# A change to a kernel

A Trainium2 kernel in raw Bass. Each change is traced through the code before it is run; then its result is given, and at the end why.

## The inputs

From the reference program:

~~~python
D_MODEL = 1024
BATCH = 1
SEQ = 1024
DEPTH = 2
DEC_BATCH = 8
DEC_SEQ = 4
PAST_LEN = 256
PAGE_SIZE = 128
N_A_LAYERS = DEPTH // 2
N_B_LAYERS = DEPTH - N_A_LAYERS
D_RNN = D_MODEL
N_LRU_BLOCKS = 8
LRU_BLOCK = D_RNN // N_LRU_BLOCKS
LRU_C = 8.0
CONV_A_WIDTH = 4
N_HEADS = 16
HEAD_DIM = D_MODEL // N_HEADS
D_FF = 3 * D_MODEL
CONV_F_WIDTH = 3
Q_BLOCK = 128
FORGET_BIAS_OFFSET = 3.0
RMS_EPS = 1e-6
kernel_name = "yoco_hawk_fox_convffn_step"
~~~

The reference program's inputs, by name, type and shape:

~~~text
x_prompt: float32 [1, 1024, 1024]
x_sample: float32 [8, 4, 1024]
cache_k: float32 [20, 128, 16, 64]
cache_v: float32 [20, 128, 16, 64]
cache_logf: float32 [20, 128, 16]
state_lru_h: float32 [1, 8, 1024]
state_lru_conv: float32 [1, 8, 3, 1024]
state_ffn_conv: float32 [2, 8, 2, 3072]
page_table: int32 [8, 2]
norm_a_g: float32 [1, 1024]
w_a_in: float32 [1, 1024, 2048]
conv_a_w: float32 [1, 4, 1024]
conv_a_b: float32 [1, 1024]
w_a_gate: float32 [1, 8, 128, 256]
b_a_gate: float32 [1, 8, 256]
lru_lambda: float32 [1, 1024]
w_a_out: float32 [1, 1024, 1024]
norm_f_g: float32 [2, 1024]
w_f_in: float32 [2, 1024, 6144]
conv_f_w: float32 [2, 3, 3072]
conv_f_b: float32 [2, 3072]
w_f_out: float32 [2, 3072, 1024]
norm_kv_g: float32 [1024]
w_kv: float32 [1024, 2064]
b_forget: float32 [16]
norm_b_g: float32 [1, 1024]
w_q: float32 [1, 1024, 1024]
w_o: float32 [1, 1024, 1024]
norm_out_g: float32 [1024]
~~~

## The kernel

This version passes the check below. Parts that the changes do not touch are left out, as marked.

~~~python
from contextlib import ExitStack
import numpy as np
import concourse.bass as bass
from concourse import mybir
F32 = mybir.dt.float32
F32R = mybir.dt.float32r
BF16 = mybir.dt.bfloat16
I32 = mybir.dt.int32
ALU = mybir.AluOpType
ACT = mybir.ActivationFunctionType
P = 128
D = 1024
KT = D // P
SEQ = 1024
DB, DS = 8, 4
NS = DB * DS
T = SEQ + NS
CH = T // 3
TAIL = SEQ - 2 * CH
NH, HD = 16, 64
NHP = NH // 2
PAST, PAGE = 256, 128
# ... lines 23 to 25 left out
FSTEPS = DF // P // FT
FJ = 2 * FT + KT
NQB = SEQ // P
WA, WF = 4, 3
EPS = 1e-6
NEG = -3.0e38
SCALE = HD ** -0.5
DK = PAST + NS
B_CONSTS = 6 + DB * NPG
UNITS = 1 + 2 * NQB
J_REC, J_BR, J_AOUT, J_F0 = 0, KT, 2 * KT, 3 * KT
J_FG = J_F0 + FSTEPS * FJ
J_QKV = J_FG + 1
J_O = J_QKV + 3 * NHP
J_F1 = J_O + KT
J_END = J_F1 + FSTEPS * FJ
# ... lines 42 to 48 stand in the diff
        base = (nc.sbuf_base + 31) // 32 * 32
        end = [base]
        def at(name, shape, dt, offset):
            return nc.alloc_sbuf_tensor_at(name, shape, dt, offset=offset)
        def region(floats):
            o = end[0]
            end[0] = o + (floats * 4 + 31) // 32 * 32
            assert end[0] <= nc.sbuf_usable_end, (end[0], nc.sbuf_usable_end)
            return o
        def sem(name):
            return ctx.enter_context(nc.semaphore(name))
        X = at("X", [P, KT, T], F32, region(KT * T))
        XH = at("XH", [P, KT, T], F32R, region(KT * T))
        XL = at("XL", [P, KT, T], F32R, region(KT * T))
        o_y = region(2 * KT * T)
        end_y = o_y + 8 * KT * T
        YH = at("YH", [P, KT, T], F32R, o_y)
        YL = at("YL", [P, KT, T], F32R, o_y + 4 * KT * T)
# ... lines 67 to 74 left out
        ident = at("ident", [P, P], F32, region(P))
# ... lines 76 to 90 left out
        XCH = at("XCH", [P, T], F32R, o); o += 4 * T
# ... lines 92 to 118 left out
        QS = at("QS", [P, T], F32, o); o += 4 * T
        KS = at("KS", [P, T], F32, o); o += 4 * T
        VS = at("VS", [P, T], F32, o); o += 4 * T
# ... lines 122 to 125 left out
        VH = at("VH", [P, NQB, P], F32R, o); o += 4 * SEQ
        VL = at("VL", [P, NQB, P], F32R, o); o += 4 * SEQ
        SB = at("SB", [P, 2, SEQ], F32, o); o += 8 * SEQ
        o_p = o
        PTH = at("PTH", [P, 2, SEQ], F32R, o); o += 8 * SEQ
        PTL = at("PTL", [P, 2, SEQ], F32R, o); o += 8 * SEQ
        NF = at("NF", [P, SEQ], F32, o); o += 4 * SEQ
        DFc = at("DFc", [P, DK], F32, o); o += 4 * DK
        SEL = at("SEL", [P, 2 * NS], F32, o); o += 8 * NS
        QD = at("QD", [P, DB, 2, DS], F32, o); o += 8 * NS
# ... lines 136 to 138 left out
        QX = QXd[:, :, :].rearrange("p a b -> p (a b)")[:, 0:2 * NS * DB].rearrange("p (b c) -> p b c", b=DB)
        DM = at("DM", [2 * NS, DK], F32, o_c + 4 * 576)
        VN = at("VN", [NS, P], F32, o_p + 12 * SEQ)
        PTD = at("PTD", [P, 3 * 2 * NS], F32, o_p + 12 * SEQ + 4 * 256)
        C0 = at("C0", [P, DK], F32, o_p)
        C1 = at("C1", [P, DK], F32, o_p + 4 * DK)
        CN = at("CN", [NS, DK], F32, o_p + 8 * DK)
        LP = at("LP", [P, NPG, DB, NH], F32, o_p + 12 * DK)
        LNX = at("LNX", [NS, DB, NH], F32, o_p + 12 * DK + 4 * 256)
        ON16 = at("ON16", [NH, SEQ], F32, o_p + 12 * DK + 4 * 384)
        maskF = at("maskF", [P, P], F32, o_p + 12 * DK + 4 * (384 + SEQ))
        o_t = o_c + 4 * 864
        nmax = at("nmax", [P, UNITS], F32, o_t)
        lsum = at("lsum", [P, UNITS], F32, o_t + 4 * 32)
        linv = at("linv", [P, UNITS], F32, o_t + 4 * 64)
        bfg = at("bfg", [NH, 1], F32, o_t + 4 * 96)
        identB = at("identB", [P, P], BF16, o_t + 4 * 128)
        maskB = at("maskB", [P, P], BF16, o_t + 4 * 192)
        psum = ctx.enter_context(nc.psum_tensor("psum", [P, 8, 512], F32))
        def acc(slot):
            return psum[:, 3 * slot:3 * slot + 3, 0:CH]
# ... lines 160 to 165 stand in the diff
        w_gained, w_hi, w_ready = sem("w_gained"), sem("w_hi"), sem("w_ready")
        job_done, acc_read = sem("job_done"), sem("acc_read")
        x_hi, x_lo, sq_done, sq_sum = sem("x_hi"), sem("x_lo"), sem("sq_done"), sem("sq_sum")
        ms_done, sqrt_done, rstd_ready = sem("ms_done"), sem("sqrt_done"), sem("rstd_ready")
        gw_hi, gw_lo, lam_step = sem("gw_hi"), sem("gw_lo"), sem("lam_step")
        a_pad, a_win, a_rows, a_conv = sem("a_pad"), sem("a_win"), sem("a_rows"), sem("a_conv")
        xc_done, xc_hi, xc_lo = sem("xc_done"), sem("xc_hi"), sem("xc_lo")
        gate_mm, gate_rd = sem("gate_mm"), sem("gate_rd")
        tanh_done, a0_done, m_done, mm2_done = sem("tanh_done"), sem("a0_done"), sem("m_done"), sem("mm2_done")
        a_done, root_done, ix_done, b_done = sem("a_done"), sem("root_done"), sem("ix_done"), sem("b_done")
        scan_done, hs_done, h_dec = sem("scan_done"), sem("hs_done"), sem("h_dec")
        br_gelu, y_done, y_hi, y_lo = sem("br_gelu"), sem("y_done"), sem("y_hi"), sem("y_lo")
        a_out = sem("a_out")
        f_pad, f_par, f_win, f_rows = sem("f_pad"), sem("f_par"), sem("f_win"), sem("f_rows")
        f_c1, f_c2, f_c3, f_gelu = sem("f_c1"), sem("f_c2"), sem("f_c3"), sem("f_gelu")
        h_done, h_hi, h_lo, f_out = sem("h_done"), sem("h_hi"), sem("h_lo"), sem("f_out")
        b_const, fg_one, fg_step, fg_act = sem("b_const"), sem("fg_one"), sem("fg_step"), sem("fg_act")
        lf_ready, lf_out, nf_out = sem("lf_ready"), sem("lf_out"), sem("nf_out")
        lnt, lnx, df_mm, df_rd, qx_zero = sem("lnt"), sem("lnx"), sem("df_mm"), sem("df_rd"), sem("qx_zero")
        nf_ld, sel_ld, mask_ready = sem("nf_ld"), sem("sel_ld"), sem("mask_ready")
        logits_seen, probs_seen = sem("logits_seen"), sem("probs_seen")
        cc_ld = [sem(f"cc_ld{b}") for b in range(DB)]
# ... lines 188 to 193 stand in the diff
        yo_done, y_out = sem("yo_done"), sem("y_out")
        def wait(eng, s, v):
            if not isinstance(v, int) or v > 0:
                eng.wait_ge(s, v)
        def wait_apart(eng, s, v, seen):
            eng.wait_ge(s, v)
            if not isinstance(v, int):
                eng.sem_inc(seen, 1)
        def fixed(first, per, step):
            return (first + per * step, 0, 0) if isinstance(step, int) else (first, per, step)
        def shape_of(J):
            for f in (J_F0, J_F1):
# ... lines 206 to 209 left out
            return KT * P, J_QKV <= J < J_O
        def load_weights(sp, src, first, per=0, step=0):
            first, per, step = fixed(first, per, step)
            J, par, (n, _) = first + per * step, first % 2, shape_of(first)
            wait(sp, w_ready, J - 1)
            sp.dma_start(WR[:, par, 0:n], src).then_inc(raw_ld[par], 16)
        def hi_weights(act, first, per=0, step=0):
            first, per, step = fixed(first, per, step)
            if first >= J_END:
                return
            J, par, (n, gained) = first + per * step, first % 2, shape_of(first)
            if gained:
                act.wait_ge(w_gained, J - J_FG + 1)
            else:
                act.wait_ge(raw_ld[par], 16 * (first // 2 + 1 + per // 2 * step))
            wait(act, job_done, J - 1)
            nc.scalar.activation(WH[:, par, 0:n], WR[:, par, 0:n], ACT.Copy).then_inc(w_hi, 1)
        def lo_weights(dve, first, per=0, step=0):
            first, per, step = fixed(first, per, step)
            if first >= J_END:
# ... lines 230 to 232 left out
            nc.vector.tensor_tensor(WL[:, par, 0:n], WR[:, par, 0:n], WH[:, par, 0:n].bitcast(F32),
                                    ALU.subtract).then_inc(w_ready, 1)
        def k_step(k, slot, wslot, xh, xl, nk, m=P):
            wh = WH[:, wslot, k * m:(k + 1) * m]
            wl = WL[:, wslot, k * m:(k + 1) * m]
            for w, x, part in ((wh, xh, 0), (wh, xl, 1), (wl, xh, 2)):
                for c in range(3):
                    mm = nc.tensor.matmul(psum[0:m, 3 * slot + c, 0:CH], w, x[:, k, c * CH:(c + 1) * CH],
# ... lines 241 to 243 left out
        def job(pe, first, per, step, xh, xl, nk=KT, before_k=None, after_k=None, m=P):
            J, par = first + per * step, first % 2
            pe.wait_ge(w_ready, J + 1)
            wait(pe, acc_read, J - 1)
            for k in range(nk):
                if before_k:
                    before_k(k)
                mm = k_step(k, par, par, xh, xl, nk, m)
                if k == nk - 1:
                    mm.then_inc(job_done, 1)
                if after_k:
                    after_k(k)
        def square_to(d):
            return RS[:, :] if d == 0 else U[:, d % 2, :]
        def split_hi(act, p, d, ready, value, gain=None, split=True):
            act.wait_ge(ready, value)
            if split and gain is None:
                nc.scalar.activation(XH[:, d, :], X[:, d, :], ACT.Copy).then_inc(x_hi, 1)
            elif split:
                nc.scalar.activation(XH[:, d, :], X[:, d, :], ACT.Identity,
                                     scale=gains[:, gain, d:d + 1]).then_inc(x_hi, 1)
            if d >= 3:
                act.wait_ge(sq_sum, 7 * p + d - 2)
            nc.scalar.activation(square_to(d), X[:, d, :], ACT.Square).then_inc(sq_done, 1)
# ... lines 268 to 315 left out
        def scaled(dve, slot, out):
            return nc.vector.tensor_tensor(thirds(out), acc(slot), thirds(RS[:, :]), ALU.mult)
# ... lines 318 to 323 left out
        def _(sp):
# ... lines 325 to 351 left out
            def ffn(L, step):
                first, fs = (J_F0, J_F1)[L], L * FSTEPS + step
# ... lines 354 to 399 left out
            def pair(c, t):
                hp, u0, last = c + 2 * t, UNITS * c + 2 * UNITS * t, c == NHP - 1
# ... lines 402 to 495 left out
        def _(act):
# ... lines 497 to 517 left out
            def decay(n):
                act.wait_ge(gate_rd, 6 * (n + 1))
                act.wait_ge(lam_step, 5)
                nc.scalar.activation(TM[:, n % 2, :], GR[:, n % 2, :], ACT.Tanh,
                                     scale=clam[:, n, 1:2]).then_inc(tanh_done, 1)
                nc.scalar.activation(GR[:, n % 2, :], GR[:, n % 2, :], ACT.Exp,
                                     scale=clam[:, n, 0:1]).then_inc(a0_done, 1)
            def coefficients(n):
# ... lines 526 to 531 left out
                nc.scalar.activation(GR[:, n % 2, :], GR[:, n % 2, :], ACT.Sqrt,
                                     scale=-1.0).then_inc(root_done, 1)
# ... lines 534 to 536 left out
            for w in range(1, J_F0 + 1):
# ... lines 538 to 548 left out
                if w - 1 < KT:
                    n = w - 1
                    act.wait_ge(xc_done, 2 * (n + 1))
                    wait(act, gate_mm, 3 * n)
                    nc.scalar.activation(XCH[:, :], XC[:, n % 2, 0:T], ACT.Copy).then_inc(xc_hi, 1)
# ... lines 554 to 561 left out
            def conv_rows(f):
                nc.scalar.activation(windows(GB[:, :], WF - 1 + SEQ, DS + WF - 1)[:, :, 0:WF - 1],
                                     fst[:, f, :, :], ACT.Copy).then_inc(f_win, 1)
            def ffn(L, step, last):
                first = (J_F0, J_F1)[L]
                act.wait_ge(f_par, 32 * (L * FSTEPS + step + 1))
                conv_rows(0)
                for j in range(FJ):
# ... lines 570 to 572 left out
                    if j < 2 * FT and j % 2 == 0:
# ... lines 574 to 576 left out
                        if f == 0:
                            wait(act, f_out, 32 * (L * FSTEPS + step))
                        nc.scalar.activation(fop[:, f, :], GB[:, SEQ:SEQ + WF - 1], ACT.Copy).then_inc(f_rows, 1)
                        nc.scalar.activation(fos[:, f, :, :],
                                             windows(GB[:, :], WF - 1 + SEQ, DS + WF - 1)[:, :, DS:],
                                             ACT.Copy).then_inc(f_rows, 1)
                        if f + 1 < FT:
                            conv_rows(f + 1)
                    elif j < 2 * FT:
                        act.wait_ge(h_done, F + 1)
                        nc.scalar.activation(FYH[:, f, :], U[:, f % 2, :], ACT.Copy).then_inc(h_hi, 1)
# ... lines 588 to 590 left out
            def ffn_layer(L):
                act.wait_ge(job_done, (J_F0, J_F1)[L])
# ... lines 593 to 605 left out
            def pair(c, t):
                hp, u0 = c + 2 * t, UNITS * c + 2 * UNITS * t
                def jq(r):
                    return J_QKV + 3 * c + r, 6, t
                wait(act, qk_done, u0)
                act.wait_ge(acc_read, J_QKV + 3 * c + 2 + 6 * t)
                nc.scalar.activation(QH[:, :], QS[:, 0:SEQ], ACT.Copy).then_inc(q_hi, 1)
                nc.scalar.activation(KH[:, :], KS[:, 0:SEQ], ACT.Copy).then_inc(k_hi, 1)
                wait(act, pv_done, u0)
                act.wait_ge(v_t, 1 + 2 * c + 4 * t)
                nc.scalar.activation(VH[:, :, :].rearrange("p a b -> p (a b)"), T_ps[:, 0:SEQ],
                                     ACT.Copy).then_inc(v_hi, 1)
                act.wait_ge(v_t, 2 + 2 * c + 4 * t)
                nc.scalar.activation(VN[:, :], O_ps[0:NS, 0:P], ACT.Copy).then_inc(vn_rd, 1)
                if c < NHP - 1:
                    hi_weights(act, *jq(4))
                for v in range(UNITS + 2):
                    if v < UNITS:
                        rows, n = (2 * NS, DK) if v == 0 else (P, P * (UNIT_OF[v][1] + 1))
                        act.wait_ge(s_read, u0 + v + 1)
                        nc.scalar.activation(SB[0:rows, v % 2, 0:n], SB[0:rows, v % 2, 0:n], ACT.Exp,
                                             bias=nmax[0:rows, v:v + 1], scale=-1.0,
                                             accum_out=lsum[0:rows, v:v + 1]).then_inc(e_done, 1)
                    if v == 1:
                        act.wait_ge(t_done, u0 + v)
                        nc.scalar.activation(PTD[:, 0:4 * NS], T_ps[:, 0:4 * NS], ACT.Copy)
                        nc.scalar.activation(PTD[0:NS, 4 * NS:6 * NS], T_ps[0:NS, 4 * NS:6 * NS],
                                             ACT.Copy).then_inc(pt_hi, 1)
                    elif 2 <= v <= UNITS:
                        n = P * (UNIT_OF[v - 1][1] + 1)
                        act.wait_ge(t_done, u0 + v)
                        act.wait_ge(pv_done, u0 + max(v - 2, 1))
                        nc.scalar.activation(PTH[:, (v - 1) % 2, 0:n], T_ps[:, 0:n],
                                             ACT.Copy).then_inc(pt_hi, 1)
                    if v >= 2:
                        act.wait_ge(pv_done, u0 + v - 1)
                        if v == 2:
                            for h in range(2):
                                rows = slice(HD * h, HD * (h + 1))
                                o_d = O_ps[rows, 0:2 * NS].rearrange("p (b h j) -> p b h j", h=2, j=DS)
                                last_ = nc.scalar.activation(
                                    X[rows, hp, SEQ:T].rearrange("p (b j) -> p b j", j=DS),
                                    o_d[:, :, h, :], ACT.Copy)
# ... lines 649 to 656 stand in the diff
                        hi_weights(act, *jq(6))
            over_pairs(act, pair)
            hi_weights(act, J_O + 1)
# ... lines 660 to 667 stand in the diff
            root(act, 3)
            ffn_layer(1)
            root(act, 4)
        @block.tensor
        def _(pe):
            def stream_ready(p):
                return lambda k: pe.wait_ge(x_lo, KT * p + k + 1)
            def gate_chunk(n, c):
                if c == 0:
                    pe.wait_ge(xc_lo, n + 1)
                    if n == 0:
                        pe.wait_ge(gw_lo, 1)
                        pe.wait_ge(sqrt_done, 3)
                wait(pe, gate_rd, 2 * (3 * n + c))
                cols = slice(c * CH, (c + 1) * CH)
                for g in range(2):
                    wh, wl = GWH[:, n, g * P:(g + 1) * P], GWL[:, n, g * P:(g + 1) * P]
                    nc.tensor.matmul(psum[:, 6 + g, 0:CH], wh, XCH[:, cols], start=True, stop=False)
                    nc.tensor.matmul(psum[:, 6 + g, 0:CH], wh, XCL[:, cols], start=False, stop=False)
                    mm = nc.tensor.matmul(psum[:, 6 + g, 0:CH], wl, XCH[:, cols], start=False, stop=True)
                mm.then_inc(gate_mm, 1)
            for J in range(J_F0):
                if J < J_AOUT:
                    n = J - 2
                    job(pe, J, 0, 0, XH, XL, before_k=stream_ready(0) if J == 0 else None,
# ... lines 693 to 696 left out
                else:
                    job(pe, J, 0, 0, YH, YL,
                        before_k=(lambda k: pe.wait_ge(y_lo, k + 1)) if J == J_AOUT else None)
            def ffn(L, step, head=False):
                first = (J_F0, J_F1)[L]
                for j in range(2 * FT):
                    job(pe, first + j, FJ, step, XH, XL,
                        before_k=stream_ready(1 + 2 * L) if head and j == 0 else None)
                    if head and j == 0:
                        mean_square(pe, 1 + 2 * L)
                for d in range(KT):
                    hidden = (lambda k: pe.wait_ge(h_lo, L * FSTEPS * FT + k + 1 + FT * step)) if d == 0 else None
                    job(pe, first + 2 * FT + d, FJ, step, FYH, FYL, nk=FT, before_k=hidden)
# ... lines 710 to 715 left out
            job(pe, J_FG, 0, 0, XH, XL, before_k=stream_ready(2), m=NH)
            mean_square(pe, 2)
            job(pe, J_QKV, 0, 0, XH, XL)
            job(pe, J_QKV + 1, 0, 0, XH, XL)
            pe.wait_ge(lf_ready, 1)
            pe.wait_ge(sqrt_done, 9)
            nc.tensor.transpose(O_ps[0:NS, 0:NH], VS[0:NH, SEQ:T], ident[0:NH, 0:NH]).then_inc(lnt, 1)
            job(pe, J_QKV + 2, 0, 0, XH, XL)
            pe.wait_ge(acc_read, J_QKV + 3)
            pe.wait_ge(b_const, 16 * B_CONSTS)
            pe.wait_ge(lnx, 1)
            nc.tensor.matmul(S_ps[:, 0:DK], LP[:, 0, :, :].rearrange("p b h -> p (b h)"), C0[:, :],
                             start=True, stop=False)
            nc.tensor.matmul(S_ps[:, 0:DK], LP[:, 1, :, :].rearrange("p b h -> p (b h)"), C1[:, :],
# ... lines 730 to 735 stand in the diff
                def project():
                    if not steps:
                        return
                    r, k = steps.pop(0)
                    first = J_QKV + 3 * (c + 1) + r
                    if k == 0:
                        pe.wait_ge(w_ready, first + 1 + 6 * t)
                        pe.wait_ge(acc_read, first + 6 * t)
                    mm = k_step(k, 0, first % 2, XH, XL, KT)
                    if k == KT - 1:
                        mm.then_inc(job_done, 1)
                def values():
                    pe.wait_ge(acc_read, J_QKV + 3 * c + 3 + 6 * t)
                    wait(pe, pt_lo, (UNITS - 1) * (c + 2 * t))
                    wait(pe, o_read, u0)
                    for kb in range(NQB):
                        mm = nc.tensor.transpose(T_ps[:, P * kb:P * (kb + 1)], VS[:, P * kb:P * (kb + 1)],
                                                 ident[:, :])
                    mm.then_inc(v_t, 1)
                    nc.tensor.transpose(O_ps[0:NS, 0:P], VS[:, SEQ:T], ident[:, :]).then_inc(v_t, 1)
                def logits(v):
                    if v > 0 or c > 0:
                        pe.wait_ge(s_read, u0 + v)
                    if v == 0:
# ... lines 760 to 762 left out
                        nc.tensor.matmul(S_ps[0:2 * NS, 0:DK], SEL[:, :], DFc[:, :], start=True, stop=False,
                                         skip_group_check=True)
                        for b in range(DB):
                            pe.wait_ge(cc_ld[b], 32 * (2 * c + 1) + 128 * t)
                            nc.tensor.matmul(S_ps[0:2 * NS, 0:PAST], QX[:, b, :], CC[:, b, :],
                                             start=False, stop=False, skip_group_check=True)
                        nc.tensor.matmul(S_ps[0:2 * NS, PAST:DK], QD[:, :, :, :].rearrange("p b h j -> p (b h j)"),
                                         KS[:, SEQ:T], start=False, stop=True,
# ... lines 771 to 773 left out
                        pe.wait_ge(mask_ready, 2)
                        pe.wait_ge(q_lo, c + 1 + 2 * t)
                        pe.wait_ge(k_lo, c + 1 + 2 * t)
                    h, i = UNIT_OF[v]
                    rows, q, n = slice(HD * h, HD * (h + 1)), slice(P * i, P * (i + 1)), P * (i + 1)
                    for a in range(0, n, 512):
                        b = min(a + 512, n)
                        for x, y, part in ((QH, KH, 0), (QH, KL, 1), (QL, KH, 2)):
                            nc.tensor.matmul(S_ps[:, a:b], x[rows, q], y[rows, a:b], start=(part == 0),
                                             stop=False, skip_group_check=True)
                    nc.tensor.matmul(S_ps[:, n - P:n], identB[:, :], maskB[:, :], start=False, stop=True,
                                     skip_group_check=True).then_inc(qk_done, 1)
# ... lines 786 to 792 stand in the diff
                                                ident[0:2 * NS, 0:2 * NS])
                        nc.tensor.transpose(T_ps[0:NS, 4 * NS:6 * NS], SB[0:2 * NS, 0, PAST:DK],
                                            ident[0:2 * NS, 0:2 * NS]).then_inc(t_done, 1)
                        return
                    if v == 1:
# ... lines 798 to 804 stand in the diff
                    mm.then_inc(t_done, 1)
                def product(v):
                    if v == 0:
                        pe.wait_ge(pt_hi, u0 + 1)
                        pe.wait_ge(vn_rd, c + 1 + 2 * t)
                        nc.tensor.matmul(O_ps[:, 0:2 * NS], VN[:, :], PTD[0:NS, 4 * NS:6 * NS],
                                         start=True, stop=False, skip_group_check=True)
                        for b in range(DB):
                            pe.wait_ge(cc_ld[b], 32 * (2 * c + 2) + 128 * t)
                            for g in range(NPG):
                                cols = slice(2 * NS * g + 2 * DS * b, 2 * NS * g + 2 * DS * (b + 1))
                                mm = nc.tensor.matmul(O_ps[:, 2 * DS * b:2 * DS * (b + 1)],
                                                      CC[:, b, PAGE * g:PAGE * (g + 1)], PTD[:, cols],
                                                      start=False, stop=(b == DB - 1 and g == NPG - 1),
                                                      skip_group_check=True)
                        mm.then_inc(pv_done, 1)
                        return
                    h, i = UNIT_OF[v]
                    pe.wait_ge(pt_lo, (UNITS - 1) * c + v + 2 * (UNITS - 1) * t)
                    pe.wait_ge(o_read, u0 + v)
# ... lines 825 to 832 stand in the diff
                for v in range(UNITS + 2):
                    if v == 0:
                        for _ in range(KSTEPS[0]):
                            project()
                    if v < UNITS:
                        logits(v)
                    if v > 0:
                        for _ in range(KSTEPS[v]):
                            project()
                    if 1 <= v <= UNITS:
                        turn(v - 1)
# ... lines 844 to 851 stand in the diff
        def _(dve):
            for d in range(KT):
                split_lo(dve, 0, d, gain=0)
                if d < 2:
                    lo_weights(dve, d)
            dve.wait_ge(const_ld, 80)
            nc.vector.scalar_tensor_tensor(clam[:, :, 0], apar[:, :, 7], -1.0, apar[:, :, 7],
                                           ALU.mult, ALU.min).then_inc(lam_step, 1)
            inverse(dve, 0)
            dve.wait_ge(lam_step, 3)
            nc.vector.scalar_tensor_tensor(clam[:, :, 1], apar[:, :, 7], 0.0, clam[:, :, 0],
                                           ALU.min, ALU.subtract).then_inc(lam_step, 1)
            dve.wait_ge(lam_step, 4)
            nc.vector.tensor_scalar(clam[:, :, 0], clam[:, :, 1], 8.0, None, ALU.mult)
            nc.vector.tensor_scalar(clam[:, :, 1], clam[:, :, 1], -4.0, None, ALU.mult).then_inc(lam_step, 1)
            dve.wait_ge(gw_hi, 1)
            nc.vector.tensor_tensor(GWL[:, :, :], GWR[:, :, :], GWH[:, :, :].bitcast(F32),
                                    ALU.subtract).then_inc(gw_lo, 1)
            def tail_b(n):
                dve.wait_ge(root_done, n + 1)
                dve.wait_ge(ix_done, n + 1)
                nc.vector.tensor_tensor(bS[:, n, :, 1:], GI[:, n % 2, SEQ:T].rearrange("p (b r) -> p b r", r=DS),
                                        GR[:, n % 2, SEQ:T].rearrange("p (b r) -> p b r", r=DS),
                                        ALU.mult).then_inc(b_done, 1)
                nc.vector.tensor_tensor(GI[:, n % 2, 0:SEQ], GI[:, n % 2, 0:SEQ], GR[:, n % 2, 0:SEQ],
                                        ALU.mult).then_inc(b_done, 1)
                dve.wait_ge(b_done, 2 * (n + 1))
                dve.wait_ge(a_done, 2 * (n + 1))
                nc.vector.tensor_tensor_scan(X[:, n, 0:SEQ], TM[:, n % 2, 0:SEQ], GI[:, n % 2, 0:SEQ], 0.0,
                                             ALU.mult, ALU.add).then_inc(scan_done, 1)
            def branch_y(n):
                dve.wait_ge(br_gelu, n + 1)
                nc.vector.tensor_tensor(U[:, n % 2, :], U[:, n % 2, :], X[:, n, :], ALU.mult).then_inc(y_done, 1)
            def branch_lo(n):
                dve.wait_ge(y_hi, n + 1)
                nc.vector.tensor_tensor(YL[:, n, :], U[:, n % 2, :], YH[:, n, :].bitcast(F32),
                                        ALU.subtract).then_inc(y_lo, 1)
            for w in range(1, J_F0 + 1):
                J, n3 = w - 1, w - 3
                if 0 <= n3 < KT:
                    dve.wait_ge(tanh_done, n3 + 1)
                    dve.wait_ge(a0_done, n3 + 1)
                    nc.vector.scalar_tensor_tensor(TM[:, n3 % 2, :], GR[:, n3 % 2, :], 1.0, TM[:, n3 % 2, :],
                                                   ALU.add, ALU.mult).then_inc(m_done, 1)
                dve.wait_ge(job_done, J + 1)
                if J < J_BR:
                    if J >= 2:
                        dve.wait_ge(a_rows, 2 * (J - 1))
                    scaled_in(dve, J % 2, RB[:, J % 2, :], WA - 1, DS + WA - 1).then_inc(acc_read, 1)
                elif J < J_AOUT:
                    n = J - J_BR
                    wait(dve, y_lo, n - 1)
                    scaled(dve, J % 2, U[:, n % 2, :]).then_inc(acc_read, 1)
                else:
                    d = J - J_AOUT
                    dve.wait_ge(x_ld[d], 32)
                    nc.vector.tensor_tensor(thirds(X[:, d, :]), acc(J % 2), thirds(X[:, d, :]),
                                            ALU.add).then_inc(acc_read, 1)
                lo_weights(dve, J + 2)
                if 0 <= n3 < KT:
                    dve.wait_ge(m_done, n3 + 1)
                    nc.vector.scalar_tensor_tensor(GR[:, n3 % 2, :], TM[:, n3 % 2, :], 2.0, TM[:, n3 % 2, :],
                                                   ALU.subtract, ALU.mult).then_inc(mm2_done, 1)
                if J < J_BR:
# ... lines 916 to 921 left out
                    dve.wait_ge(acc_read, J + 1)
                    nc.vector.tensor_scalar(XC[:, b, 0:CW], RB[:, b, 3:RW], apar[:, J, 3:4], apar[:, J, 4:5],
                                            ALU.mult, ALU.add).then_inc(a_conv, 1)
                    for s in (2, 1):
                        dve.wait_ge(a_conv, 3 * J + 3 - s)
                        nc.vector.scalar_tensor_tensor(XC[:, b, 0:CW], RB[:, b, s:s + CW], apar[:, J, s:s + 1],
                                                       XC[:, b, 0:CW], ALU.mult, ALU.add).then_inc(a_conv, 1)
                    dve.wait_ge(a_conv, 3 * J + 3)
                    nc.vector.scalar_tensor_tensor(XC[:, b, 0:SEQ], RB[:, b, 0:SEQ], apar[:, J, 0:1],
                                                   XC[:, b, 0:SEQ], ALU.mult, ALU.add).then_inc(xc_done, 1)
                    nc.vector.scalar_tensor_tensor(
# ... lines 933 to 935 left out
                        ALU.mult, ALU.add).then_inc(xc_done, 1)
                if 0 <= n3 < KT:
                    tail_b(n3)
                if J < J_BR:
                    dve.wait_ge(xc_hi, J + 1)
                    nc.vector.tensor_tensor(XCL[:, :], XC[:, J % 2, 0:T], XCH[:, :].bitcast(F32),
                                            ALU.subtract).then_inc(xc_lo, 1)
                if w == 10:
                    dve.wait_ge(b_done, 2 * KT)
                    dve.wait_ge(a_done, 2 * KT)
                    nc.vector.tensor_tensor_scan(hS[:, :, :, :].rearrange("p n b r -> p (n b r)"),
                                                 aS[:, :, :, :].rearrange("p n b r -> p (n b r)"),
                                                 bS[:, :, :, :].rearrange("p n b r -> p (n b r)"), 0.0,
                                                 ALU.mult, ALU.add).then_inc(hs_done, 1)
# ... lines 950 to 966 left out
            def ffn(L, step, last):
                first = (J_F0, J_F1)[L]
# ... lines 969 to 972 left out
                for j in range(FJ):
# ... lines 974 to 976 left out
                    if j < 2 * FT and j % 2 == 0:
# ... lines 978 to 986 left out
                        nc.vector.tensor_scalar(CB[:, c, 0:FW], GB[:, 2:GW], fpar[:, f, 2:3], fpar[:, f, 3:4],
                                                ALU.mult, ALU.add).then_inc(f_c1, 1)
                        dve.wait_ge(f_c1, F + 1)
                        nc.vector.scalar_tensor_tensor(CB[:, c, 0:FW], GB[:, 1:1 + FW], fpar[:, f, 1:2],
                                                       CB[:, c, 0:FW], ALU.mult, ALU.add).then_inc(f_c2, 1)
                        dve.wait_ge(f_c2, F + 1)
                        nc.vector.scalar_tensor_tensor(CB[:, c, 0:SEQ], GB[:, 0:SEQ], fpar[:, f, 0:1],
                                                       CB[:, c, 0:SEQ], ALU.mult, ALU.add).then_inc(f_c3, 1)
                        nc.vector.scalar_tensor_tensor(
# ... lines 996 to 998 left out
                            ALU.mult, ALU.add).then_inc(f_c3, 1)
                    elif j < 2 * FT:
                        wait(dve, h_lo, F - 1)
                        scaled(dve, slot, U[:, f % 2, :]).then_inc(acc_read, 1)
                        lo_weights(dve, first + j + 2, FJ, step)
                        dve.wait_ge(f_gelu, F + 1)
                        dve.wait_ge(acc_read, J + 1)
                        nc.vector.tensor_tensor(U[:, f % 2, :], U[:, f % 2, :], CB[:, f % 2, 0:T],
                                                ALU.mult).then_inc(h_done, 1)
                        if f == FT - 1:
                            hidden_lo(f)
                    else:
                        d = j - 2 * FT
                        nc.vector.tensor_tensor(thirds(X[:, d, :]), acc(slot), thirds(X[:, d, :]),
                                                ALU.add).then_inc(acc_read, 1)
# ... lines 1014 to 1023 left out
            dve.wait_ge(job_done, J_FG + 1)
            zf, lf = KS[0:NH, :], VS[0:NH, :]
            nc.vector.tensor_tensor(thirds(zf), psum[0:NH, 0:3, 0:CH], thirds(RS[0:NH, :]),
                                    ALU.mult).then_inc(acc_read, 1)
            dve.wait_ge(acc_read, J_FG + 1)
# ... lines 1029 to 1031 left out
            nc.vector.scalar_tensor_tensor(lf, zf, -1.0, zf, ALU.mult, ALU.min).then_inc(fg_step, 1)
            dve.wait_ge(fg_act, 2)
            nc.vector.scalar_tensor_tensor(lf, zf, 0.0, lf, ALU.min, ALU.subtract).then_inc(lf_ready, 1)
            dve.wait_ge(lf_ready, 1)
            dve.wait_ge(fg_one, 1)
            nc.vector.tensor_tensor_scan(KS[0:NH, 0:SEQ], ON16[:, :], lf[:, 0:SEQ], 0.0,
                                         ALU.mult, ALU.add).then_inc(fg_step, 1)
            dve.wait_ge(fg_step, 3)
            nc.vector.tensor_scalar(KS[0:NH, 0:SEQ], KS[0:NH, 0:SEQ], -1.0 / SCALE, None,
                                    ALU.mult).then_inc(fg_step, 1)
            dve.wait_ge(job_done, J_QKV + 1)
            scaled(dve, J_QKV % 2, QS[:, :]).then_inc(acc_read, 1)
# ... lines 1044 to 1047 left out
            dve.wait_ge(job_done, J_QKV + 2)
            dve.wait_ge(nf_out, 16)
            scaled(dve, (J_QKV + 1) % 2, KS[:, :]).then_inc(acc_read, 1)
            lo_weights(dve, J_FG + 4)
            dve.wait_ge(lnt, 1)
            nc.vector.tensor_copy(LNX[:, :, :], O_ps[0:NS, 0:NH].unsqueeze(1).to_broadcast([NS, DB, NH])
                                  ).then_inc(lnx, 1)
            def v_in(c, t):
                dve.wait_ge(job_done, J_QKV + 3 * c + 3 + 6 * t)
                wait(dve, v_t, 2 * c + 4 * t)
                wait(dve, v_out, 16 * c + 32 * t)
                scaled(dve, (J_QKV + 2) % 2 if c == 0 else 0, VS[:, :]).then_inc(acc_read, 1)
# ... lines 1060 to 1062 left out
            nc.vector.tensor_copy(DFc[:, :], S_ps[:, 0:DK]).then_inc(df_rd, 1)
            dve.wait_ge(qx_zero, 2)
            dve.wait_ge(f_out, 32 * FSTEPS)
            def pair(c, t):
                hp, u0 = c + 2 * t, UNITS * c + 2 * UNITS * t
# ... lines 1068 to 1070 left out
                nc.vector.tensor_tensor(QL[:, :], QS[:, 0:SEQ], QH[:, :].bitcast(F32), ALU.subtract
                                        ).then_inc(q_lo, 1)
                for h in range(2):
                    rows = slice(HD * h, HD * (h + 1))
                    q = QS[rows, SEQ:T].rearrange("p (b j) -> p b j", j=DS)
                    nc.vector.tensor_copy(QXd[rows, :, DS * h:DS * (h + 1)], q).then_inc(qd_done, 1)
                    nc.vector.tensor_copy(QD[rows, :, h, :], q).then_inc(qd_done, 1)
                dve.wait_ge(k_hi, c + 1 + 2 * t)
                nc.vector.tensor_tensor(KL[:, :], KS[:, 0:SEQ], KH[:, :].bitcast(F32), ALU.subtract
                                        ).then_inc(k_lo, 1)
                dve.wait_ge(v_hi, c + 1 + 2 * t)
                nc.vector.tensor_tensor(VL[:, :, :].rearrange("p a b -> p (a b)"), T_ps[:, 0:SEQ],
                                        VH[:, :, :].rearrange("p a b -> p (a b)").bitcast(F32), ALU.subtract
                                        ).then_inc(v_lo, 1)
                if c < NHP - 1:
                    lo_weights(dve, J_QKV + 3 * c + 4, 6, t)
                for v in range(UNITS + 1):
                    if v < UNITS:
                        rows, n = (2 * NS, DK) if v == 0 else (P, P * (UNIT_OF[v][1] + 1))
                        wait(dve, t_done, u0 + max(v - 1, 0))
                        if v in (1, 1 + NQB):
                            dve.wait_ge(nf_ld, 16 * (2 * c + 1 + (v > 1)) + 64 * t)
                        wait_apart(dve, qk_done, u0 + v + 1, logits_seen)
                        nc.vector.tensor_tensor_reduce(
# ... lines 1095 to 1127 stand in the diff
                nc.vector.tensor_tensor(thirds(X[:, d, :]), acc((J_O + d) % 2), thirds(XH[:, d, :].bitcast(F32)),
                                        ALU.add).then_inc(acc_read, 1)
                lo_weights(dve, J_O + d + 2)
                dve.wait_ge(acc_read, J_O + d + 1)
                nc.vector.tensor_tensor(X[:, d, :], X[:, d, :], XL[:, d, :].bitcast(F32),
                                        ALU.add).then_inc(res_done, 1)
                if d > 0:
                    split_lo(dve, 3, d - 1, gain=4)
            split_lo(dve, 3, KT - 1, gain=4)
            inverse(dve, 3)
            ffn_layer(1)
            inverse(dve, 4)
            for d in range(KT):
                nc.vector.scalar_tensor_tensor(X[:, d, :], X[:, d, :], gains[:, 5, d:d + 1], RS[:, :],
                                               ALU.mult, ALU.mult).then_inc(yo_done, 1)
def over_pairs(eng, pair):
    pair(0, 0)
    with eng.Fori(0, (NHP - 4) // 2) as t:
        pair(1, t)
        pair(2, t)
    for c in range(NHP - 3, NHP):
        pair(c, 0)
def _constants():
    keys, t = np.arange(PAST), np.arange(PAGE)
    first = np.where(t[:, None] <= keys[None, :], -1.0 / SCALE, 0.0)
    second = np.where(t[:, None] + PAGE <= keys[None, :], -1.0 / SCALE, 0.0)
    new = np.full((PAGE, NS), -1.0 / SCALE)
    b, j = np.arange(NS) // DS, np.arange(NS) % DS
    own = (b[:, None] == b[None, :]) & (j[:, None] <= j[None, :])
    cn = np.concatenate([np.zeros((NS, PAST)), np.where(own, -1.0 / SCALE, 0.0)], axis=1)
    rb, rj = np.arange(2 * NS) // (2 * DS), np.arange(2 * NS) % DS
    seen = (rb[:, None] == b[None, :]) & (j[None, :] <= rj[:, None])
    dm = np.concatenate([np.zeros((2 * NS, PAST)), np.where(seen, 0.0, NEG)], axis=1)
    row = np.arange(P)
    rh = np.arange(2 * NS) // DS % 2
# ... lines 1163 to 1179 left out
def kernel(x_prompt, x_sample, cache_k, cache_v, cache_logf, state_lru_h, state_lru_conv, state_ffn_conv,
# ... lines 1181 to 1234 left out
    def rows(y):
# ... lines 1236 to 1249 left out
~~~

## The check

Each version is built for the chip and then run in the instruction-level simulator with its race detector on. The run must end, and the outputs must be finite and agree with the reference within bounds. A version can fail by a data race, a semaphore race, a deadlock, NaN or inf, wrong values, a read of memory that it has not written, or a refusal by the build. The simulator fills memory that was never written with NaN and refuses most reads of bytes that still belong to an earlier tile.

## Change 1, to the kernel above

~~~diff
--- before.py
+++ after.py
@@ -42,7 +42,6 @@
 BLOCKS = [7, 0, 6, 1, 5, 2, 4, 3]
 UNIT_OF = [None] + [(h, i) for h in range(2) for i in BLOCKS]
 KSTEPS = [3] + [1] * 16 + [3, 2]
-SLOT_OF_JOB_END = {5: 0, 13: 1, 18: 2}
 def hybrid_step_kernel(nc, ins, outs):
     ctx = ExitStack()
     with ctx:
@@ -160,6 +159,9 @@
         S_ps = psum[:, 3:5, :].rearrange("p a b -> p (a b)")
         T_ps = psum[:, 5:7, :].rearrange("p a b -> p (a b)")
         O_ps = psum[:, 7, :]
+        def turned(d):
+            first = 6 if d % 2 == 0 else 0
+            return psum[:, first:first + 2, :].rearrange("p a b -> p (a b)")
         gain_ld, ones_ld, const_ld, gw_ld = sem("gain_ld"), sem("ones_ld"), sem("const_ld"), sem("gw_ld")
         x_ld = [sem(f"x_ld{n}") for n in range(KT)]
         raw_ld = [sem("raw_ld0"), sem("raw_ld1")]
@@ -188,6 +190,7 @@
         q_hi, q_lo, k_hi, k_lo, qd_done = sem("q_hi"), sem("q_lo"), sem("k_hi"), sem("k_lo"), sem("qd_done")
         v_t, v_hi, v_lo, vn_rd = sem("v_t"), sem("v_hi"), sem("v_lo"), sem("vn_rd")
         qk_done, s_read, e_done, rl_done = sem("qk_done"), sem("s_read"), sem("e_done"), sem("rl_done")
+        o_turned = sem("o_turned")
         p_norm, t_done, pt_hi, pt_lo = sem("p_norm"), sem("t_done"), sem("pt_hi"), sem("pt_lo")
         pv_done, o_read, k_out, v_out = sem("pv_done"), sem("o_read"), sem("k_out"), sem("v_out")
         o_hi, o_lo, res_mid, res_done = sem("o_hi"), sem("o_lo"), sem("res_mid"), sem("res_done")
@@ -649,8 +652,9 @@
                             last_.then_inc(o_read, 1)
                         else:
                             h, i = UNIT_OF[v - 2]
-                            nc.scalar.activation(X[HD * h:HD * (h + 1), hp, P * i:P * (i + 1)],
-                                                 O_ps[0:HD, 0:P], ACT.Copy).then_inc(o_read, 1)
+                            act.wait_ge(rl_done, u0 + v - 1)
+                            nc.scalar.activation(X[:, hp, P * i + HD * h:P * i + HD * (h + 1)], O_ps[:, 0:HD],
+                                                 ACT.Copy, scale=linv[:, v - 2:v - 1]).then_inc(o_read, 1)
                     if v == 6 and c < NHP - 1:
                         hi_weights(act, *jq(5))
                     if v == 14 and c < NHP - 1:
@@ -660,8 +664,10 @@
             act.wait_ge(k_out, 16 * NHP)
             act.wait_ge(v_out, 16 * NHP)
             act.wait_ge(o_read, UNITS * NHP)
+            nc.scalar.activation(YH[:, :, SEQ:T], X[:, :, SEQ:T], ACT.Copy).then_inc(o_hi, 1)
             for d in range(KT):
-                nc.scalar.activation(YH[:, d, :], X[:, d, :], ACT.Copy).then_inc(o_hi, 1)
+                act.wait_ge(o_turned, d + 1)
+                nc.scalar.activation(YH[:, d, 0:SEQ], turned(d), ACT.Copy).then_inc(o_hi, 1)
             for d in range(KT):
                 hi_weights(act, J_O + d + 2)
                 split_hi(act, 3, d, res_done, d + 1, gain=4)
@@ -730,6 +736,12 @@
                              start=False, stop=False)
             nc.tensor.matmul(S_ps[:, 0:DK], LNX[:, :, :].rearrange("p b h -> p (b h)"), CN[:, :],
                              start=False, stop=True).then_inc(df_mm, 1)
+            def turn_output(d):
+                wait(pe, o_lo, d)
+                for i in range(NQB):
+                    mm = nc.tensor.transpose(turned(d)[:, P * i:P * (i + 1)], X[:, d, P * i:P * (i + 1)],
+                                             ident[:, :])
+                mm.then_inc(o_turned, 1)
             def pair(c, t):
                 u0, last = UNITS * c + 2 * UNITS * t, c == NHP - 1
                 steps = [] if last else [(r, k) for r in range(3) for k in range(KT)]
@@ -786,7 +798,7 @@
                 def turn(v):
                     if v == 0:
                         pe.wait_ge(v_lo, c + 1 + 2 * t)
-                        wait_apart(pe, p_norm, u0 + v + 1, probs_seen)
+                        wait_apart(pe, p_norm, c + 1 + 2 * t, probs_seen)
                         for g in range(2):
                             nc.tensor.transpose(T_ps[:, 2 * NS * g:2 * NS * (g + 1)],
                                                 SB[0:2 * NS, 0, PAGE * g:PAGE * (g + 1)],
@@ -798,7 +810,7 @@
                         pe.wait_ge(pt_hi, u0 + 1)
                     else:
                         pe.wait_ge(pt_lo, (UNITS - 1) * c + v - 1 + 2 * (UNITS - 1) * t)
-                    pe.wait_ge(p_norm, u0 + v + 1)
+                    pe.wait_ge(e_done, u0 + v + 1)
                     for kb in range(UNIT_OF[v][1] + 1):
                         mm = nc.tensor.transpose(T_ps[:, P * kb:P * (kb + 1)],
                                                  SB[:, v % 2, P * kb:P * (kb + 1)], ident[:, :])
@@ -825,8 +837,8 @@
                     cols = slice(HD * h, HD * (h + 1))
                     for kb in range(i + 1):
                         keys = slice(P * kb, P * (kb + 1))
-                        for x, y, part in ((VH, PTH, 0), (VH, PTL, 1), (VL, PTH, 2)):
-                            mm = nc.tensor.matmul(O_ps[0:HD, 0:P], x[:, kb, cols], y[:, v % 2, keys],
+                        for x, y, part in ((PTH, VH, 0), (PTH, VL, 1), (PTL, VH, 2)):
+                            mm = nc.tensor.matmul(O_ps[:, 0:HD], x[:, v % 2, keys], y[:, kb, cols],
                                                   start=(kb == 0 and part == 0), stop=(kb == i and part == 2))
                     mm.then_inc(pv_done, 1)
                 values()
@@ -844,8 +856,15 @@
                     if v >= 2:
                         product(v - 2)
             over_pairs(pe, pair)
+            pe.wait_ge(o_read, UNITS * NHP)
+            pe.wait_ge(acc_read, J_O)
+            turn_output(0)
+            def next_output(k):
+                if k + 1 < KT:
+                    turn_output(k + 1)
+                pe.wait_ge(o_lo, k + 2)
             for d in range(KT):
-                job(pe, J_O + d, 0, 0, YH, YL, before_k=(lambda k: pe.wait_ge(o_lo, k + 1)) if d == 0 else None)
+                job(pe, J_O + d, 0, 0, YH, YL, before_k=next_output if d == 0 else None)
             ffn_layer(1)
             mean_square(pe, 4)
         @block.vector
@@ -1095,33 +1114,39 @@
                             SB[0:rows, v % 2, 0:n], S_ps[0:rows, 0:n], DM[:, :] if v == 0 else NF[:, 0:n],
                             -SCALE, 3.0e38, ALU.add, ALU.min, nmax[0:rows, v:v + 1]).then_inc(s_read, 1)
                     if v == 6 and c < NHP - 1:
-                        dve.wait_ge(job_done, J_QKV + 3 * c + 4 + 6 * t)
-                        scaled(dve, 0, QS[:, :]).then_inc(acc_read, 1)
                         lo_weights(dve, J_QKV + 3 * c + 5, 6, t)
                     if v == 14 and c < NHP - 1:
-                        dve.wait_ge(job_done, J_QKV + 3 * c + 5 + 6 * t)
-                        dve.wait_ge(k_out, 16 * (c + 1) + 32 * t)
-                        scaled(dve, 0, KS[:, :]).then_inc(acc_read, 1)
                         lo_weights(dve, J_QKV + 3 * c + 6, 6, t)
-                    if v < UNITS:
-                        dve.wait_ge(e_done, u0 + v + 1)
-                        nc.vector.reciprocal(linv[0:rows, v:v + 1], lsum[0:rows, v:v + 1]).then_inc(rl_done, 1)
-                    if v >= 2:
+                    if 1 <= v <= UNITS:
+                        rows = 2 * NS if v == 1 else P
+                        dve.wait_ge(e_done, u0 + v)
+                        nc.vector.reciprocal(linv[0:rows, v - 1:v], lsum[0:rows, v - 1:v]).then_inc(rl_done, 1)
+                    if v == 1:
+                        dve.wait_ge(rl_done, u0 + 1)
+                        nc.vector.tensor_scalar(SB[0:rows, 0, 0:DK], SB[0:rows, 0, 0:DK],
+                                                linv[0:rows, 0:1], None, ALU.mult).then_inc(p_norm, 1)
+                    if 2 <= v <= UNITS:
                         m = P * (UNIT_OF[v - 1][1] + 1)
                         dve.wait_ge(pt_hi, u0 + v)
                         dve.wait_ge(pv_done, u0 + max(v - 2, 1))
                         nc.vector.tensor_tensor(PTL[:, (v - 1) % 2, 0:m], T_ps[:, 0:m],
                                                 PTH[:, (v - 1) % 2, 0:m].bitcast(F32), ALU.subtract
                                                 ).then_inc(pt_lo, 1)
-                    if v < UNITS:
-                        dve.wait_ge(rl_done, u0 + v + 1)
-                        nc.vector.tensor_scalar(SB[0:rows, v % 2, 0:n], SB[0:rows, v % 2, 0:n],
-                                                linv[0:rows, v:v + 1], None, ALU.mult).then_inc(p_norm, 1)
+                    if v == 5 and c < NHP - 1:
+                        dve.wait_ge(job_done, J_QKV + 3 * c + 4 + 6 * t)
+                        scaled(dve, 0, QS[:, :]).then_inc(acc_read, 1)
+                    if v == 13 and c < NHP - 1:
+                        dve.wait_ge(job_done, J_QKV + 3 * c + 5 + 6 * t)
+                        dve.wait_ge(k_out, 16 * (c + 1) + 32 * t)
+                        scaled(dve, 0, KS[:, :]).then_inc(acc_read, 1)
             over_pairs(dve, pair)
             lo_weights(dve, J_O + 1)
+            dve.wait_ge(o_hi, 1)
+            nc.vector.tensor_tensor(YL[:, :, SEQ:T], X[:, :, SEQ:T], YH[:, :, SEQ:T].bitcast(F32),
+                                    ALU.subtract).then_inc(o_lo, 1)
             for d in range(KT):
-                dve.wait_ge(o_hi, d + 1)
-                nc.vector.tensor_tensor(YL[:, d, :], X[:, d, :], YH[:, d, :].bitcast(F32),
+                dve.wait_ge(o_hi, d + 2)
+                nc.vector.tensor_tensor(YL[:, d, 0:SEQ], turned(d), YH[:, d, 0:SEQ].bitcast(F32),
                                         ALU.subtract).then_inc(o_lo, 1)
             for d in range(KT):
                 dve.wait_ge(job_done, J_O + d + 1)
~~~

### Trace

1. The hunks, in order.
 - The constant `SLOT_OF_JOB_END` goes.
 - `turned(d)` is added: PSUM banks 6-7 for even d, 0-1 for odd d.
 - The semaphore `o_turned` is added.
 - ACT: prompt output is copied from `O_ps[:, 0:HD]` with `scale=linv`, into X as [query, head dim], behind `rl_done`.
 - ACT: YH is written as one tail plus eight pieces from `turned(d)`.
 - PE: `turn_output`.
 - PE: `p_norm` is counted once per pair; `turn(v)` waits `e_done`.
 - PE: `product` swaps operands.
 - PE: `next_output` interleaves with job J_O.
 - DVE: reciprocals lag one unit, only unit 0 is normalised, QS and KS drains move to the ends of trips 5 and 13, and YL has nine pieces.

2. Removed constant. No printed line uses `SLOT_OF_JOB_END`; whether an omitted one does cannot be read.

3. Banks of `turned` against the J_O job. `FSTEPS*FJ = 48 + 8*FSTEPS` is even (24 hidden tiles), so J_FG is even, J_QKV odd, and J_O = J_QKV + 24 odd. Job J_O therefore uses slot 1, banks 3-5. `turned` uses 6-7 and 0-1, so the interleaved transposes miss the accumulating group. The Trainium skill's PSUM page says a `first_mm` clears bits only in its own bank, so the partial sums survive.

4. Could `turn_output(0)` hit live data in banks 6-7? T_ps is banks 5-6 and O_ps is 7. PE waits `o_read, UNITS * NHP`, so bank 7 is read. Bank 6 was last read by the PTL subtract, and `product(16)` of pair 7 already waited its `pt_lo`. Banks 0-1: `acc_read, J_O` covers every earlier job. S_ps in 3-4: `turn(16)` waited `e_done`, which follows `s_read`. All are closed before the first write.

5. Counts of `o_turned`, `o_hi`, `o_lo`.
 - The tail gives `o_hi` = 1 and `o_lo` = 1. Piece d waits `o_turned >= d+1`, gives `o_hi` = d+2, then `o_lo` = d+2.
 - `turn_output(d)` reuses the banks of piece d-2 and waits `o_lo >= d`, exactly that piece's count. d=1 uses fresh banks 0-1.
 - `next_output(0)`: `turn_output(1)`, then `o_lo >= 2`, so YL piece 0 is there. Middle, k=3: turn 4 waits 4, then 5. k=7: no turn, `o_lo >= 9`, which is the final total.
 - Job J_O+1 in banks 0-2 comes after piece 7 has been read.
 - ACT and DVE read the same banks for piece d, but DVE waits `o_hi >= d+2`, ACT's completion. ACT's next piece is in the other banks. No collision.

6. Does the head tail of X reach the matmuls? YH and YL tails cover `[:, :, SEQ:T]`, and any wait of `o_lo >= 2` follows tail count 1. YH overwriting attention buffers, if they share bytes, still stands after `k_out`, `v_out`, and all of `o_read`. YL writes follow `o_hi >= 1`, which carries the same waits.

7. Orientation. A matmul gives lhsT.T @ rhs. `PTH[:, v % 2, keys]` is [key, query], `VH[:, kb, cols]` is [key, 64], so O_ps is [query, 64]. It goes to columns `P*i + HD*h`; for each i the two heads make a 128x128 block [query, h*64+dim]. The transpose puts h*64+dim on partitions and queries on columns, the layout YH had. The 8 blocks times 2 heads fill 1024 columns. `linv` for a unit is per query, and query is now the partition: the scale applies per row correctly. The three hi/lo products are hi-hi, hi-lo, lo-hi as before. Unnormalised exponentials are at most 1 after the max subtraction, and lsum is at least about 1.

8. Is `linv` written before ACT uses it? ACT at trip v uses column v-2 and waits `rl_done >= u0 + v - 1`. DVE trip w writes column w-1 and is increment w, so column v-2 is increment v-1. First use v=3: column 1, count u0+2. Last v=18: column 16, u0+17. Increments per pair are 17 = UNITS, matching u0. For reuse by the next pair: `values()` waits `o_read >= u0` before new logits, so a new `e_done` and reciprocal cannot precede the old reads. `lsum` is overwritten by the next Exp only after ACT itself waited `rl_done` u0+17.

9. Unit 0. `p_norm` rises once per pair; PE waits `c + 1 + 2 * t`, the pair index plus 1. DVE trip 1 waits `rl_done >= u0+1`, scales SB slot 0 in rows 0-63, columns 0-287. The reassigned `rows` is used only after the reduce of that trip. Slot 0 is overwritten at trip 2 after `t_done >= u0+1`, that is, after `turn(0)`.

10. Other SB slots. `turn(v)` reads SB after `e_done >= u0+v+1`, the Exp of that unit. The reduce of unit v+2 waits `t_done >= u0+v+1`. No writer remains between.

11. Deadlock by moved drains? `KSTEPS` sums: 3 at trip 0, 8 at trip 5, 16 at trip 13, 24 at trip 18. PE trip 5 finishes the Q job after `logits(5)`; DVE waits for it at the end of trip 5, after the PTL that needed `turn(4)`, issued later still on PE. PE trip 6, `k == 0`, needs `acc_read` from that drain and weights prepared at the pair's start: both are ahead. DVE trip 6 stops in `lo_weights` for ACT's `hi_weights` of trip 6; ACT needs `s_read` u0+7 (DVE's reduce of trip 6, issued ahead of `lo_weights`), and `t_done` u0+6 (turn(5): `pt_lo` of unit 4, `e_done` 6), `pv_done` u0+5 (product(4): `pt_lo` of unit 4) and `rl_done` u0+5, these three resting on DVE trip 5 or earlier. Trip 14 repeats this with the KS drain at 13: product(12), `rl_done` u0+13, `acc_read` all available. The `k_out` wait now comes slightly earlier; SP's loop is left out, but that store concerns the current KS. At v=17 and 18 nothing new waits.

12. QS written at trip 5: QH, QL, QXd, QD were made before the unit loop, with DVE waiting on QH. KS at trip 13: the decode matmul over `KS[:, SEQ:T]` ended with unit 0's `qk_done`. Closed.

13. Legality. ACT with a [P,1] scale pointer: the Trainium skill's ScalarE page allows scale as a per-partition pointer; the function here is Copy, where the other printed scaled activations use Identity, which leaves a small doubt about the builder. Transposes are fp32 in, fp32 to PSUM, one bank each of 128 columns. DVE subtracts take one PSUM input.

14. Weighing. The riskiest new access is `turn_output(k + 1)` rewriting banks still being split by ACT and DVE; `wait(pe, o_lo, d)` closes it with the exact count. The moved drains are the next risk and the trips run through. The remaining doubts are omitted lines and Copy with a pointer scale. The forecast is that the version passes.

Verdict before the run: it passes the check (chance of passing: 83 in 100).

### Result

The version passed the check.

## Why change 1 passed

A near version failed with a data race:

~~~text
PsumBankConflict: PSUM bank conflict (core 0): Activation READ(psum) and the earlier PE WRITE(psum) both use PSUM bank 7, partitions 0-31, and nothing orders them: the earlier instruction is PE instruction #7525 and engine Activation is only synchronized with PE instructions through #7524.
Prior Instruction I-11455 :  PE Matmult wait:S[o_read]>=2 out=[dt.float32@psum_set+3712:[[4096, 64], [1, 128]]] in=[dt.float32@ident_61_set:[[128, 128], [1, 128]], dt.float32@OS_123_set+64:[[128, 128], [1, 64]]] start_tensor_calc=True stop_tensor_calc=True is_transpose=True tile_size=(128, 64) tile_position=(0, 0)  update:S[o_turned]++1
[cut]
~~~

From that version to this one (the hunks that bear on the fault; 4 others are left out):

~~~diff
--- before.py
+++ after.py
@@ -161,4 +160,7 @@
         T_ps = psum[:, 5:7, :].rearrange("p a b -> p (a b)")
         O_ps = psum[:, 7, :]
+        def turned(d):
+            first = 6 if d % 2 == 0 else 0
+            return psum[:, first:first + 2, :].rearrange("p a b -> p (a b)")
         gain_ld, ones_ld, const_ld, gw_ld = sem("gain_ld"), sem("ones_ld"), sem("const_ld"), sem("gw_ld")
         x_ld = [sem(f"x_ld{n}") for n in range(KT)]
@@ -650,8 +652,8 @@
                             last_.then_inc(o_read, 1)
                         else:
+                            h, i = UNIT_OF[v - 2]
                             act.wait_ge(rl_done, u0 + v - 1)
-                            wait(act, o_turned, (UNITS - 1) * c + max(v - 4, 0) + 2 * (UNITS - 1) * t)
-                            nc.scalar.activation(OS[:, v % 2, :], O_ps[:, 0:HD], ACT.Copy,
-                                                 scale=linv[:, v - 2:v - 1]).then_inc(o_read, 1)
+                            nc.scalar.activation(X[:, hp, P * i + HD * h:P * i + HD * (h + 1)], O_ps[:, 0:HD],
+                                                 ACT.Copy, scale=linv[:, v - 2:v - 1]).then_inc(o_read, 1)
                     if v == 6 and c < NHP - 1:
                         hi_weights(act, *jq(5))
@@ -662,7 +664,9 @@
             act.wait_ge(k_out, 16 * NHP)
             act.wait_ge(v_out, 16 * NHP)
-            act.wait_ge(xo_done, (UNITS - 1) * NHP)
+            act.wait_ge(o_read, UNITS * NHP)
+            nc.scalar.activation(YH[:, :, SEQ:T], X[:, :, SEQ:T], ACT.Copy).then_inc(o_hi, 1)
             for d in range(KT):
-                nc.scalar.activation(YH[:, d, :], X[:, d, :], ACT.Copy).then_inc(o_hi, 1)
+                act.wait_ge(o_turned, d + 1)
+                nc.scalar.activation(YH[:, d, 0:SEQ], turned(d), ACT.Copy).then_inc(o_hi, 1)
             for d in range(KT):
                 hi_weights(act, J_O + d + 2)
@@ -733,4 +737,10 @@
             nc.tensor.matmul(S_ps[:, 0:DK], LNX[:, :, :].rearrange("p b h -> p (b h)"), CN[:, :],
                              start=False, stop=True).then_inc(df_mm, 1)
+            def turn_output(d):
+                wait(pe, o_lo, d)
+                for i in range(NQB):
+                    mm = nc.tensor.transpose(turned(d)[:, P * i:P * (i + 1)], X[:, d, P * i:P * (i + 1)],
+                                             ident[:, :])
+                mm.then_inc(o_turned, 1)
             def pair(c, t):
                 u0, last = UNITS * c + 2 * UNITS * t, c == NHP - 1
@@ -832,10 +842,6 @@
                                                   start=(kb == 0 and part == 0), stop=(kb == i and part == 2))
                     mm.then_inc(pv_done, 1)
-                def back(v):
-                    pe.wait_ge(o_read, u0 + v + 1)
-                    wait(pe, xo_done, (UNITS - 1) * c + v - 1 + 2 * (UNITS - 1) * t)
-                    nc.tensor.transpose(O_ps[0:HD, P:2 * P], OS[:, v % 2, :], ident[:, :]).then_inc(o_turned, 1)
                 values()
-                for v in range(UNITS + 3):
+                for v in range(UNITS + 2):
                     if v == 0:
                         for _ in range(KSTEPS[0]):
@@ -843,16 +849,21 @@
                     if v < UNITS:
                         logits(v)
-                    if 0 < v < len(KSTEPS):
+                    if v > 0:
                         for _ in range(KSTEPS[v]):
                             project()
                     if 1 <= v <= UNITS:
                         turn(v - 1)
-                    if 2 <= v < UNITS + 2:
+                    if v >= 2:
                         product(v - 2)
-                    if v >= 4:
-                        back(v - 3)
             over_pairs(pe, pair)
+            pe.wait_ge(o_read, UNITS * NHP)
+            pe.wait_ge(acc_read, J_O)
+            turn_output(0)
+            def next_output(k):
+                if k + 1 < KT:
+                    turn_output(k + 1)
+                pe.wait_ge(o_lo, k + 2)
             for d in range(KT):
-                job(pe, J_O + d, 0, 0, YH, YL, before_k=(lambda k: pe.wait_ge(o_lo, k + 1)) if d == 0 else None)
+                job(pe, J_O + d, 0, 0, YH, YL, before_k=next_output if d == 0 else None)
             ffn_layer(1)
             mean_square(pe, 4)
@@ -1136,7 +1142,10 @@
             over_pairs(dve, pair)
             lo_weights(dve, J_O + 1)
+            dve.wait_ge(o_hi, 1)
+            nc.vector.tensor_tensor(YL[:, :, SEQ:T], X[:, :, SEQ:T], YH[:, :, SEQ:T].bitcast(F32),
+                                    ALU.subtract).then_inc(o_lo, 1)
             for d in range(KT):
-                dve.wait_ge(o_hi, d + 1)
-                nc.vector.tensor_tensor(YL[:, d, :], X[:, d, :], YH[:, d, :].bitcast(F32),
+                dve.wait_ge(o_hi, d + 2)
+                nc.vector.tensor_tensor(YL[:, d, 0:SEQ], turned(d), YH[:, d, 0:SEQ].bitcast(F32),
                                         ALU.subtract).then_inc(o_lo, 1)
             for d in range(KT):
~~~

The weakest place is PSUM bank 7, which PE writes and ACT reads. In the passing version `product(v)` for units past 0 waits `o_read >= u0 + v` before writing `O_ps`, and ACT reads after `pv_done`. No other PE write to bank 7 is issued between a product and its read. The transposes come after the pairs, behind `pe.wait_ge(o_read, UNITS * NHP)`. There `turned(d)` alternates banks 6-7 and 0-1, and `wait(pe, o_lo, d)` holds piece d until piece d-2 has been subtracted.

The near version issued `back(v - 3)` straight after `product(v - 2)`, into `O_ps[0:HD, P:2 * P]`. The message's offset 3712 is 7*512+128, that transpose; `OS` offset 64 and `o_read >= 2` fit `back(1)` at trip 4. The ACT instruction is not printed; it is likely the read of product(2). Its `pv_done` covers PE only through #7524, likely product(2)'s last matmul, while the transpose is #7525. The columns are disjoint, but the bank is shared.

The deciding rule, two engines kept apart by bank and quadrant, stands in the message and the Trainium skill's PSUM page. How the near version would behave on a chip was not run.

The trace in hindsight. Steps 4 and 5 decided it: all `o_read` before `turn_output(0)`, then `o_lo >= d` matching the tail plus pieces 0 to d-2. Step 11 is false in "At v=17 and 18 nothing new waits": ACT newly waits `rl_done` at u0+16 and u0+17 there, as step 8 itself counts, and DVE supplies u0+17 at trip 17. Step 13 is false in "the other printed scaled activations use Identity": `ACT.Tanh` and `ACT.Exp` also take `scale=clam[...]` pointers. The pass settles the doubt about `ACT.Copy` with a pointer scale for the build and simulator, and the unseen use of `SLOT_OF_JOB_END`. Step 2 and the QH wait in step 12 rested on left-out lines.

To carry over. When a change adds transposes into a PSUM bank that another engine drains, check every PE write issued between the producing matmul and that drain by bank and quadrant, not by column.
